# A change to a kernel

A Trainium2 kernel in raw Bass. Each change is traced through the code before it is run; then its result is given, and at the end why.

## The inputs

From the reference program:

~~~python
D_MODEL = 1024
BATCH = 1
SEQ = 512
DEPTH = 2
DEC_BATCH = 8
DEC_SEQ = 16
PAST_LEN = 512
CHUNK = 64
N_EVEN = (DEPTH + 1) // 2
N_ODD = DEPTH // 2
HEAD_DIM = 64
MIX_WIDTH = D_MODEL
FOX_WIDTH = MIX_WIDTH // 2
FOX_HEADS = FOX_WIDTH // HEAD_DIM
RW_WIDTH = MIX_WIDTH - FOX_WIDTH
RW_HEADS = RW_WIDTH // HEAD_DIM
W_LORA = 64
A_LORA = 64
G_LORA = 128
FOX_COLS = 3 * FOX_WIDTH + FOX_HEADS
RW_OFF_W = 3 * RW_WIDTH
RW_OFF_A = RW_OFF_W + W_LORA
RW_OFF_G = RW_OFF_A + A_LORA
RW_COLS = RW_OFF_G + G_LORA
EVEN_IN = FOX_COLS + RW_COLS
Q_BLOCK = 128
GM_CHUNK = 128
GM_GROUPS = 8
GM_WIDTH = D_MODEL
GM_GDIM = GM_WIDTH // GM_GROUPS
D_FF = 2816
FFN_RES_SCALE = 0.5
RMS_EPS = 1e-6
LN_EPS = 1e-5
GN_EPS = 64e-5
kernel_name = 'fox_rwkv7_gmlp_streaming_step'
~~~

The reference program's inputs, by name, type and shape:

~~~text
x_prompt: float32 [1, 512, 1024]
x_sample: float32 [8, 16, 1024]
cache_fox_k: float32 [1, 8, 512, 8, 64]
cache_fox_v: float32 [1, 8, 512, 8, 64]
cache_fox_logf: float32 [1, 8, 512, 8]
state_rwkv: float32 [1, 8, 8, 64, 64]
state_rwkv_shift: float32 [1, 8, 1, 1792]
norm_g: float32 [2, 6, 1024]
ffn_w_in: float32 [2, 2, 1024, 5632]
ffn_w_out: float32 [2, 2, 2816, 1024]
even_w_in: float32 [1, 1024, 3336]
fox_bf: float32 [1, 8]
rw_mu: float32 [1, 1792]
rw_w0: float32 [1, 512]
rw_w2: float32 [1, 64, 512]
rw_a0: float32 [1, 512]
rw_a2: float32 [1, 64, 512]
rw_g2: float32 [1, 128, 512]
rw_kk: float32 [1, 512]
rw_ka: float32 [1, 512]
rw_rk: float32 [1, 8, 64]
rw_ln_g: float32 [1, 512]
rw_ln_b: float32 [1, 512]
even_w_out: float32 [1, 1024, 1024]
gm_w_in: float32 [1, 1024, 2048]
gm_ln_g: float32 [1, 1024]
gm_ln_b: float32 [1, 1024]
gm_w_s: float32 [1, 8, 128, 128]
gm_b_s: float32 [1, 8, 128]
gm_w_out: float32 [1, 1024, 1024]
~~~

## The kernel

This version passes the check below. Parts that the changes do not touch are left out, as marked.

~~~python
import math
from contextlib import ExitStack
import concourse.bass as bass
from concourse import mybir
F32 = mybir.dt.float32
F32R = mybir.dt.float32r
ALU = mybir.AluOpType
ACT = mybir.ActivationFunctionType
AX = mybir.AxisListType.X
P = 128
D = 1024
KD = D // P
SEQ = 512
NSEQ, NEW = 8, 16
TT = SEQ // P + NSEQ * NEW // P
TOK = TT * P
HALF = TOK // 2
# ... lines 18 to 21 left out
FOXH, HEAD = 8, 64
FOXW = FOXH * HEAD
# ... lines 24 to 36 left out
def columns(table):
    at, out = 0, {}
# ... lines 39 to 96 left out
def step_counts(steps):
    at, n = {}, 0
# ... lines 99 to 107 left out
def before(stage, what):
    total = 0
    for name, counts in STAGES.items():
        if name == stage:
            return total
        total += counts[what]
    raise KeyError(stage)
def build(nc, io):
    ctx = ExitStack()
    with ctx:
        def sb(name, shape, dt=F32):
            return ctx.enter_context(nc.sbuf_tensor(name, shape, dt))
        def sem(name):
            return ctx.enter_context(nc.semaphore(name))
        x = sb("x", [P, TT, D])
        y = sb("y", [P, TT, D])
        act_hi = sb("act_hi", [P, KD, TOK], F32R)
        act_lo = sb("act_lo", [P, KD, TOK], F32R)
        with ExitStack() as gated_stage:
            u_bias = gated_stage.enter_context(nc.sbuf_tensor("u_bias", [P, KD, TOK], F32))
        pair_raw = [sb(f"pair_raw{i}", [P, KD, P]) for i in range(2)]
        with ExitStack() as states:
            state_raw, streams_state = (states.enter_context(nc.sbuf_tensor(n, [P, 4, NSEQ, HEAD], F32))
# ... lines 131 to 145 left out
        ident = sb("ident", [P, P])
# ... lines 147 to 157 left out
        with ExitStack() as even:
# ... lines 159 to 164 left out
            with ExitStack() as fox:
# ... lines 166 to 168 left out
                vtok = fb("vtok", [P, TT, FOXW])
                att_const = fb("att_const", [P, ATT_N])
                rmax, nmax = fb("rmax", [P, 8]), fb("nmax", [P, 8])
                esum, rsum = fb("esum", [P, 8]), fb("rsum", [P, 8])
# ... lines 173 to 179 left out
                q_blocks = pair_cols[:, :, :].rearrange("p b (k c) -> p b k c", k=4)
# ... lines 181 to 212 left out
        tri_ones, tri_streams, causal = (att[n] for n in ("tri_ones", "tri_streams", "causal"))
        yflat = y[:, :, :].rearrange("p t d -> p (t d)")
        ktok = yflat[:, 0:TT * FOXW].rearrange("p (t c) -> p t c", c=FOXW)
        last_rows = yflat[0:9, 2560:2560 + 14 * P]
        prev = [norm_buf[:, D * i:D * i + 1 + TOK] for i in range(2)]
# ... lines 218 to 224 stand in the diff
        kt_cache = [pair_raw[i][:, :, :].rearrange("p (a k) c -> p a (k c)", a=2) for i in range(2)]
        prob2, prob_t2 = xn_buf[:, 0:TOK], xn_buf[:, TOK:2 * TOK]
        c_all, out2 = xn_buf[0:NSEQ * FOXH, 2 * TOK:3 * TOK], xn_buf[:, 3 * TOK:3 * TOK + P]
        rwc = {n: rw_const[:, RWC_AT[n]] for n in RWC if "reset" not in n}
        two_heads, eye, stream_rows = (rwc[n] for n in ("two_heads", "eye", "stream_rows"))
        def level_mask(lv):
            return rwc["levels"][:, (lv - 1) * HEAD:lv * HEAD]
# ... lines 232 to 235 left out
        t2_prompt = yflat[:, 3584:4104].rearrange("p (n c) -> p n c", c=1 + HEAD)
# ... lines 237 to 243 left out
        raw0, raw1 = (pair_raw[i][:, :, :].rearrange("p k c -> p (k c)") for i in range(2))
# ... lines 245 to 250 left out
        ps = ctx.enter_context(nc.psum_tensor("ps", [P, 8, 512], F32))
# ... lines 252 to 257 left out
        s_pair_read = [sem("gate_read"), sem("up_read")]
# ... lines 259 to 278 left out
        s_store, s_rsp = sem("y_stored"), sem("prompt_state_stored")
        s_f_raw, s_f_hi, s_f_split, s_f_mm = (sem(n) for n in ("f_raw_loaded", "f_hi_written", "f_split", "f_products"))
        s_att_const, s_z, s_fa, s_logf = (sem(n) for n in ("att_const_loaded", "f_logits", "f_functions", "logf_done"))
        s_last, s_kt, s_kt_read = (sem(n) for n in ("last_cols_copied", "k_turned", "k_read"))
        s_mu0, s_mu, s_mx = sem("prev_zeroed"), sem("mu_rest_set"), [sem(f"prev{i}_scaled") for i in range(2)]
# ... lines 284 to 291 stand in the diff
        s_rwd, s_rwa, s_rwe, s_rwp = (sem(f"rw_{n}_steps") for n in ("dve", "act", "pe", "pool"))
        s_gm, s_ws0, s_wt, s_wt_read = (sem(n) for n in (
            "spatial_loaded", "ws_new_cleared", "spatial_turned", "spatial_read"))
        s_mean, s_vsq, s_vroot, s_vinv, s_offset, s_v, s_v_gain, s_v_new, s_new_v = (sem(n) for n in (
            "v_mean", "v_squares", "v_root", "v_inverse", "v_offset", "v_normalised", "new_v_times_gain", "new_v_done",
# ... lines 297 to 301 left out
        s_sel0, s_sel, s_qb0, s_qkn = (sem(n) for n in ("sel_all_cleared", "sel_all_set", "q_blocks_cleared", "qk_new_set"))
# ... lines 303 to 305 left out
        s_sc2, s_mn2, s_ex2, s_rs2, s_pt2, s_ptr2 = (sem(n + "2") for n in (
            "scores", "minimum", "exponentials", "row_sum_inverse", "prob_turned", "prob_t_read"))
# ... lines 308 to 316 left out
        def sp_pair(sp, n, src_of):
            for c in range(2):
                sp.wait_ge(s_pair_lo[c], n + 1)
                sp.dma_start(pair_raw[c][:, :, :], src_of(c)).then_inc(s_pair_raw[c], 16)
# ... lines 321 to 327 left out
        def act_split_pair(act, c, n):
            act.wait_ge(s_pair_raw[c], (n + 1) * 16)
            act.wait_ge(s_pair_mm[c], n + 1)
            act.activation(pair_hi[c][:, :, :], pair_raw[c][:, :, :], ACT.Copy).then_inc(s_pair_hi[c], 1)
        def dve_split_pair(dve, c, n):
            dve.wait_ge(s_pair_hi[c], n + 1)
            dve.tensor_tensor(pair_lo[c][:, :, :], pair_raw[c][:, :, :], pair_hi[c][:, :, :].bitcast(F32),
                              ALU.subtract).then_inc(s_pair_lo[c], 1)
        def ring(base):
            return 2 if base == before("even_in", 1) else RING
        def act_split_row(act, i, base, half_base):
# ... lines 339 to 349 left out
            act.activation(row_hi[i % n][:, :], raw, ACT.Copy).then_inc(s_row_hi, 1)
        def dve_split_row(dve, i, base):
# ... lines 352 to 356 left out
            dve.tensor_tensor(row_lo[i % n][:, :], raw, row_hi[i % n][:, :].bitcast(F32),
                              ALU.subtract).then_inc(s_row_lo, 1)
        def pe_pair(pe, n):
            for c in range(2):
                pe.wait_ge(s_pair_lo[c], n + 2)
                pe.wait_ge(s_pair_read[c], n + 1)
                for k in range(KD):
                    for w, a in ((pair_hi, act_hi), (pair_hi, act_lo), (pair_lo, act_hi)):
                        for h in range(2):
                            mm = pe.matmul(ps[:, 2 * c + h, 0:HALF], w[c][:, k, :],
                                           a[:, k, h * HALF:(h + 1) * HALF],
                                           start=(k == 0 and w is pair_hi and a is act_hi),
                                           stop=(k == KD - 1 and w is pair_lo))
                mm.then_inc(s_pair_mm[c], 1)
        def pe_first_pair(pe, n, m=None):
            for c in range(2):
                pe.wait_ge(s_pair_lo[c], n + 2)
                pe.wait_ge(s_pair_read[c], n + 1)
            for h in range(2):
                if m is not None:
                    pe.wait_ge(s_alo, 5 * m + (5 if h else 3))
                for c in range(2):
                    for k in range(KD):
                        if m is not None and h == 0 and (c, k) in TURN_AT:
                            pe_turn(pe, m, 3 + c)
                        for w, a in ((pair_hi, act_hi), (pair_hi, act_lo), (pair_lo, act_hi)):
                            mm = pe.matmul(ps[:, 2 * c + h, 0:HALF], w[c][:, k, :],
                                           a[:, k, h * HALF:(h + 1) * HALF],
                                           start=(k == 0 and w is pair_hi and a is act_hi),
# ... lines 386 to 402 left out
        def pe_rows(pe, kt, groups, base, group_base, left_hi, left_lo, left_ready, m=None, first=0, pairs_read=None):
            def products(g, k, t):
                row_products(pe, kt, base, left_hi, left_lo, g, k, t)
            for g in range(groups):
                by_row = kt - TAIL if m is not None and g == groups - 1 else kt
                for k in range(first if g == 0 else 0, by_row):
# ... lines 409 to 411 left out
                    for t in range(TT):
                        if k == 0 and g % 2 == 0 and t == 0:
                            pe.wait_ge(s_evict, (group_base + g) * TT + 1)
                        if k == 0 and g == 0 and t == TT - 1 and pairs_read is not None:
                            for h in range(2):
                                pe.wait_ge(s_pair_read[h], pairs_read)
# ... lines 418 to 485 left out
        def act_ffn(act, f, m):
            for c in range(FF_CHUNKS):
                n0, r0, h0, g0 = ffn_counts(f"ffn{f}", c)
                def tile(j, last):
# ... lines 490 to 493 left out
                    act.wait_ge(s_pair_read[1], n0 + j + 1)
                    act.activation(silu[:, :, :], wide(0), ACT.Silu).then_inc(s_pair_read[0], 1)
                    act.wait_ge(s_pair_read[1], n0 + j + 2)
                    act.activation(halves(hid_hi, j), hid[:, :, :], ACT.Copy).then_inc(s_hid_hi, 1)
# ... lines 498 to 510 left out
        def dve_ffn(dve, f):
            for c in range(FF_CHUNKS):
                n0, r0, h0, g0 = ffn_counts(f"ffn{f}", c)
                hb = hid_base(f, c)
                def tile(j, last):
# ... lines 516 to 518 left out
                    dve.wait_ge(s_pair_read[0], n0 + j + 2)
                    dve.wait_ge(s_hid_lo, hb + j + 1)
                    dve.tensor_tensor(hid[:, :, :], silu[:, :, :], wide(2), ALU.mult).then_inc(s_pair_read[1], 1)
                    dve.wait_ge(s_hid_hi, hb + j + 1)
                    dve.tensor_tensor(halves(hid_lo, j), hid[:, :, :], halves(hid_hi, j).bitcast(F32),
                                      ALU.subtract).then_inc(s_hid_lo, 1)
# ... lines 525 to 536 left out
                def evict(g, t):
# ... lines 538 to 542 left out
                    else:
                        dve.wait_ge(s_evict, g0 * TT + 1)
                        dve.tensor_tensor(dst, dst, ps[:, bank, :], ALU.add).then_inc(s_evict, 1)
# ... lines 546 to 570 left out
        def act_turned(act, m, t):
            act.wait_ge(s_tr, 5 * m + t + 1)
            b = TURN_BANKS[t]
            act.activation(act_hi[:, :, t * P:(t + 1) * P],
                           ps[:, b:b + 2, :].rearrange("p a (k c) -> p (a k) c", c=P), ACT.Copy).then_inc(s_ahi, 1)
# ... lines 576 to 616 left out
        def dve_turned(dve, m, t):
            dve.wait_ge(s_ahi, 5 * m + t + 1)
            b = TURN_BANKS[t]
            cols = slice(t * P, (t + 1) * P)
            dve.tensor_tensor(act_lo[:, :, cols],
                              ps[:, b:b + 2, :].rearrange("p a (k c) -> p (a k) c", c=P),
                              act_hi[:, :, cols].bitcast(F32), ALU.subtract).then_inc(s_alo, 1)
# ... lines 624 to 631 left out
        def dve_norm(dve, m, scale, evict):
            dve.wait_ge(s_sq[0], 10 * (m - 1) + TT)
            dve.tensor_scalar(stat[:, 7, :], stat[:, 0, :], 1 / D / scale ** 2, RMS_EPS / scale ** 2,
                              ALU.mult, ALU.add).then_inc(s_bias, 1)
            dve.wait_ge(s_gpost, 16 * m)
            for s in range(TT):
# ... lines 638 to 651 left out
                dve.scalar_tensor_tensor(out=x[:, s, :], in0=y[:, s, :], scalar=stat[:, 2, s:s + 1],
                                         in1=x[:, s, :], op0=ALU.mult, op1=ALU.add).then_inc(s_xnew, 1)
# ... lines 654 to 688 left out
        NQ, NQK, NRW = 2, 4, 7
        Q_SCALE = -(HEAD ** -0.5)
        ew_in = io["even_w_in"][0].rearrange("(k p) n -> p k n", p=P)
        def sp_even_in(sp):
# ... lines 693 to 695 left out
            sp.dma_start(bf_all[:, :], io["fox_bf"].broadcast_to([P, FOXH])).then_inc(s_f_raw, 16)
# ... lines 697 to 705 left out
            sp.dma_start(att_const[:, :], io["att_const"]).then_inc(s_att_const, 16)
# ... lines 707 to 712 left out
        def pe_even_in(pe):
# ... lines 714 to 717 left out
            pe.transpose(ps[:, 5, 128:240], shift_rows[:, :], ident[0:112, 0:112]).then_inc(s_par, 1)
# ... lines 719 to 721 left out
            for h in range(2):
                cols = slice(h * HALF, (h + 1) * HALF)
# ... lines 724 to 729 left out
            for h in range(2):
                pe.wait_ge(s_pair_read[h], n0 + NQK + NRW + 1)
# ... lines 732 to 737 left out
        def act_even_in(act):
            n0, r0, h0 = before("even_in", 0), before("even_in", 1), before("even_in", 1) // 2
            act.wait_ge(s_f_raw, 32)
            act.activation(f_hi[:, :, :], f_raw[:, :, :], ACT.Copy).then_inc(s_f_hi, 1)
            def tile(n, dst, last, scale=1.0):
# ... lines 743 to 745 left out
                act.activation(dst, wide(0), ACT.Copy, scale=scale).then_inc(s_pair_read[0], 1)
# ... lines 747 to 754 left out
            act.activation(par[:, 34:42], ps[:, 5, 34:42], ACT.Copy, scale=0.5).then_inc(s_par, 1)
# ... lines 756 to 760 left out
            for j in range(NRW):
                n = n0 + NQK + j
                for c in range(2):
                    i = 2 * j + c
                    act.wait_ge(s_pair_mm[c], n + 2)
                    if j:
                        act.wait_ge(s_pair_read[c], n + 1)
# ... lines 768 to 770 left out
                    act.activation(prev[c][:, SEQ:TOK].rearrange("p (s t) -> p s t", t=NEW)[:, :, 0], mu_shift[:, i, :],
                                   ACT.Copy).then_inc(s_mx[c], 1)
# ... lines 773 to 785 left out
        def dve_even_in(dve):
# ... lines 787 to 790 left out
            def tile(n, dst, last, scale=None):
# ... lines 792 to 794 left out
                if scale is None:
                    dve.tensor_copy(dst, wide(2)).then_inc(s_pair_read[1], 1)
                else:
                    dve.tensor_scalar(dst, wide(2), scale, None, ALU.mult).then_inc(s_pair_read[1], 1)
# ... lines 799 to 802 left out
            with dve.Fori(NQ, NQK) as j:
# ... lines 804 to 808 left out
            dve.tensor_scalar(mu_rest, par[:, 0:14], -1.0, 1.0, ALU.mult, ALU.add)
            dve.tensor_tensor(mu_shift, ps[:, 5, 128:240].rearrange("p (s i) -> p i s", s=NSEQ),
                              par[:, 0:14].rearrange("p (i o) -> p i o", o=1).broadcast_to([P, 14, NSEQ]),
                              ALU.mult).then_inc(s_mu, 1)
            dve.wait_ge(s_mu, 1)
            for j in range(NRW):
                n = n0 + NQK + j
                for c in range(2):
# ... lines 817 to 821 left out
                    dve.scalar_tensor_tensor(out=halves(rw, i), in0=wide(2 * c), scalar=mu_rest[:, i:i + 1],
                                             in1=prev[c][:, 0:TOK].rearrange("p (a b) -> p a b", a=2),
                                             op0=ALU.mult, op1=ALU.add).then_inc(s_pair_read[c], 1)
                    if j < NRW - 1:
# ... lines 826 to 832 left out
            dve.tensor_tensor(logf[:, :, :], ps[:, 1, 0:TT * FOXH].rearrange("p (t h) -> p t h", h=FOXH),
                              bf_all[:, :].rearrange("p (o h) -> p o h", o=1).broadcast_to([P, TT, FOXH]),
                              ALU.add).then_inc(s_z, 1)
            for k in range(2, KD):
                dve_split_row(dve, k, r0)
            for t in range(TT):
                wait_output(dve, 0, t, KD, r0, g0)
                dve.tensor_copy(vtok[:, t, :], ps[:, EVEN_BANKS[t], :]).then_inc(s_evict, 1)
            dve.wait_ge(s_fa, 3)
            dve.wait_ge(s_z, 1)
            dve.scalar_tensor_tensor(out=logf[:, :, :], in0=logf[:, :, :], scalar=0.0, in1=f_tmp[:, :, :],
                                     op0=ALU.min, op1=ALU.subtract).then_inc(s_logf, 1)
        def pe_even_outputs(pe):
            e0 = before("even_in", 2)
            pe.wait_ge(s_evict, (e0 + 1) * TT + 1)
            pe.wait_ge(s_z, 1)
            for t in range(TT):
                for p in range(4):
                    mm = pe.transpose(ps[:, t, p * P:(p + 1) * P], qk[:, 4 + p, t * P:(t + 1) * P], ident[:, :])
                mm.then_inc(s_kt, 1)
            for i in range(2 * NRW):
                if i == 12:
                    pe.wait_ge(s_kt_read, 1)
                mm = pe.transpose(ps[0:9, (5, 6, 7, 0)[i // 4], i % 4 * P:(i % 4 + 1) * P],
                                  last_cols[:, i, :], ident[:, :])
# ... lines 858 to 866 left out
        def sp_even_outputs(sp):
            sp.wait_ge(s_evict, (before("even_in", 2) + 1) * TT + 1)
            store(sp, io["fv_p"][0, 0].rearrange("(t p) h d -> p t (h d)", p=P), vtok[:, 0:4, :])
            store(sp, io["fv_s"][0].rearrange("s t h d -> (s t) (h d)"), vtok[:, 4, :])
# ... lines 871 to 879 left out
        def pe_prompt_c(pe):
            pe.wait_ge(s_att_const, 16)
# ... lines 882 to 887 left out
        def dve_prompt_c(dve):
            dve.wait_ge(s_c, 1)
            dve.tensor_copy(c8, ps[0:FOXH, 1, :]).then_inc(s_c8, 1)
            for h in range(1, FOXH, 2):
                dve.wait_ge(s_cr, h + 1)
                dve.tensor_copy(c_rows[:, h, :], ps[:, h, :]).then_inc(s_crd, 1)
        def pe_prompt_rows(pe):
            pe.wait_ge(s_hr, 1)
            pe.wait_ge(s_c8, 1)
            for h in range(FOXH):
                pe.matmul(ps[:, h, :], head_rows[0:FOXH, h, :], c8, start=True, stop=True).then_inc(s_cr, 1)
        def act_prompt_rows(act):
            for h in range(0, FOXH, 2):
                act.wait_ge(s_cr, h + 1)
                act.activation(c_rows[:, h, :], ps[:, h, :], ACT.Copy).then_inc(s_cra, 1)
# ... lines 903 to 916 stand in the diff
            exponentials(0)
# ... lines 918 to 925 stand in the diff
                if n < PSTEPS:
                    p, qt, kl, b = pstep(n)
                    act.wait_ge(s_pt, 2 * n + 1)
                    if n >= 1:
                        act.wait_ge(s_o, n)
                    act.activation(prob_t[0][:, 0:kl], ps[:, 4, 0:kl], ACT.Copy).then_inc(s_pta, 1)
        def dve_prompt(dve):
            def biased(n):
# ... lines 934 to 975 stand in the diff
                if n >= 2:
                    pe.wait_ge(s_bs, 2 * n - 2)
# ... lines 978 to 996 stand in the diff
                pe.wait_ge(s_pta, n + 1)
# ... lines 998 to 1009 stand in the diff
            for n in range(PSTEPS + 1):
                if n + 1 < PSTEPS:
                    scores(n + 1)
                if n >= 1:
# ... lines 1014 to 1019 stand in the diff
            for b in range(NSEQ):
                sp.dma_start(f_all[:, :, FOXH * b:FOXH * b + FOXH],
                             io["cache_fox_logf"][0, b].rearrange("(t p) h -> p t h", p=P)).then_inc(s_fall, 16)
            sp.wait_ge(s_store, sum(stores))
            sp.dma_start(new_mask, io["new_mask"].rearrange("p (b c) -> p b c", c=P)).then_inc(s_att_const, 16)
# ... lines 1025 to 1037 stand in the diff
                  .then_inc(s_vc[slot], 16)
        def pe_streams(pe):
            def keys(b):
                pe.wait_ge(s_kc[b % 2], 16 * (b // 2 + 1))
                if b:
                    pe.wait_ge(s_kta, b)
                    pe.wait_ge(s_ktd, b)
                for p in range(4):
                    if p == 2 and b >= 2:
                        turn_out(b - 2)
                    if p == 3 and b >= 2:
                        pe.wait_ge(s_on2, b - 1)
                    for k in range(4):
                        mm = pe.transpose(ps[:, p, k * P:(k + 1) * P], k_cache[b % 2][:, k, p * P:(p + 1) * P],
                                          ident[:, :])
                    if p % 2:
                        mm.then_inc(s_tk, 1)
            def forgets():
                pe.wait_ge(s_fall, 16 * NSEQ)
                rows = slice(0, NSEQ * FOXH)
# ... lines 1058 to 1064 left out
            def scores(b):
                pe.wait_ge(s_kta, b + 1)
                pe.wait_ge(s_ktd, b + 1)
                for p in range(4):
                    pe.matmul(ps[32 * p:32 * p + 32, 4, :], q_blocks[:, b, p, :], kt_cache[p // 2][:, p % 2, :],
                              start=True, stop=False, skip_group_check=True)
                for p in range(4):
                    pe.matmul(ps[32 * p:32 * p + 32, 5, 0:P], q_blocks[:, b, p, :], k_new[:, p, :],
# ... lines 1073 to 1076 left out
                pe.matmul(ps[:, 5, 0:P], ident[:, :], new_mask[:, b, :], start=False, stop=True,
                          skip_group_check=True).then_inc(s_sc2, 1)
            def turn(b):
# ... lines 1080 to 1083 left out
                for k in range(5):
                    mm = pe.transpose(flat[:, 6 * 512 + k * P:6 * 512 + (k + 1) * P], prob2[:, k * P:(k + 1) * P],
                                      ident[:, :])
                mm.then_inc(s_pt2, 1)
            def products(b):
                pe.wait_ge(s_ptr2, b + 1)
                pe.wait_ge(s_vc[b % 2], 16 * (b // 2 + 1))
                for k in range(5):
                    for p in range(4):
                        v = v_cache[b % 2][:, k, p * P:(p + 1) * P] if k < 4 else vtok[:, 4, p * P:(p + 1) * P]
# ... lines 1094 to 1096 left out
            def turn_out(b):
                pe.wait_ge(s_on2, b + 1)
                pe.transpose(ps[:, 7, P:2 * P], out2, ident[:, :]).then_inc(s_ot2, 1)
            pe.wait_ge(s_ol, PSTEPS)
            pe.wait_ge(s_att_const, 32)
# ... lines 1102 to 1106 left out
            scores(0)
            for b in range(NSEQ):
                if b + 1 < NSEQ:
                    keys(b + 1)
                else:
                    turn_out(b - 1)
                turn(b)
                if b + 1 < NSEQ:
                    scores(b + 1)
                products(b)
            turn_out(NSEQ - 1)
# ... lines 1118 to 1121 left out
        def act_streams(act):
            def keys(b):
# ... lines 1124 to 1126 left out
                act.activation(kt_cache[0], ps[:, 0:2, :], ACT.Copy).then_inc(s_kta, 1)
# ... lines 1128 to 1133 left out
            def turned(b):
# ... lines 1135 to 1137 left out
                act.activation(prob_t2[:, :], flat[:, 6 * 512:6 * 512 + TOK], ACT.Copy).then_inc(s_ptr2, 1)
            def outputs(b):
                act.wait_ge(s_ot2, b + 1)
                act.activation(diagonal(act_hi, 0, b), products(0), ACT.Copy)
                act.activation(diagonal(act_hi, 1, b), products(1), ACT.Copy).then_inc(s_oh2, 1)
            keys(0)
            act.wait_ge(s_call, 1)
            act.activation(c_all, flat[0:NSEQ * FOXH, 6 * 512:6 * 512 + TOK], ACT.Copy).then_inc(s_callr, 1)
# ... lines 1146 to 1155 left out
        def dve_streams(dve):
# ... lines 1157 to 1166 left out
            def scaled(b):
# ... lines 1168 to 1171 left out
                dve.tensor_scalar(out2, ps[:, 3, 0:P], rsum[:, 0:1], None, ALU.mult).then_inc(s_on2, 1)
            def total(b):
# ... lines 1174 to 1176 left out
                dve.reciprocal(rsum[:, 0:1], esum[:, 0:1]).then_inc(s_rs2, 1)
            def outputs(b):
                dve.wait_ge(s_oh2, b + 1)
                for h in range(2):
                    ins = dve.tensor_tensor(diagonal(act_lo, h, b), products(h), diagonal(act_hi, h, b).bitcast(F32),
                                            ALU.subtract)
# ... lines 1183 to 1196 left out
        def pool_fox_setup(pool):
            pool.wait_ge(s_xnew, 5)
            pool.memset(head_rows[0:FOXH, :, :], 0.0).then_inc(s_hr0, 1)
            pool.memset(sel_all[:, :, :], 0.0).then_inc(s_sel0, 1)
            pool.wait_ge(s_hr0, 1)
            pool.affine_select(out=head_rows[0:FOXH, :, :], in_=head_rows[0:FOXH, :, :], compare_op=ALU.not_equal,
                               fill=1.0, base=0, pattern=[[-1, FOXH], [0, P]], channel_multiplier=1).then_inc(s_hr, 1)
            pool.wait_ge(s_sel0, 1)
# ... lines 1205 to 1226 stand in the diff
            return v.rearrange("p (k o) -> p k o", o=1).broadcast_to([P, n, c])
        def same(v, n):
            return v.rearrange("p (o c) -> p o c", o=1).broadcast_to([P, n, v.shape[-1]])
        def head(j, h):
            return slice(P * j + HEAD * h, P * j + HEAD * h + HEAD)
        def part(n):
            return slice(HEAD * n, HEAD * n + HEAD)
        def columns_of(X):
            return slice(P * X, P * X + P)
# ... lines 1236 to 1298 left out
        def act_gate(act, X, step):
            act.wait_ge(s_rwe, E["lora_g", X])
            step(act.activation(gate[X % 3][:, :], ps[:, 6, :], ACT.Copy), "gate+")
# ... lines 1302 to 1304 left out
        def act_inverse(act, X, step):
            act.wait_ge(s_rwa, A["log", X])
            step(act.activation(t7, t7, ACT.Exp, scale=-0.5), "inverse+")
        def dve_kkr(dve, X, step):
            step(dve.tensor_tensor(F4(t6), mixed(X, 4, 8), stretch(p_kk, 4, P), ALU.mult), "kkr+")
        def dve_sig_g(dve, X, step):
            dve.wait_ge(s_rwa, A["tanh_g", X])
            step(dve.tensor_scalar(sig_g[:, :], sig_g[:, :], 0.5, 0.5, ALU.mult, ALU.add), "sig_g+")
        def dve_scan(dve, X, step):
            dve.wait_ge(s_rwa, A["sig_w", X])
            step(dve.tensor_scalar(t0, t0, DECAY, DECAY, ALU.mult, ALU.add), "e+")
            dve.wait_ge(s_rwd, V["e", X])
            step(dve.tensor_tensor_scan(t1, reset_s if X == LAST else reset_p, t0, 0.0, ALU.mult, ALU.add), "scan+")
        def dve_kmod(dve, X, step):
# ... lines 1319 to 1321 left out
            step(dve.scalar_tensor_tensor(out=F4(t8), in0=F4(t5), scalar=-1.0, in1=stretch(p_ka, 4, P),
                                          op0=ALU.add, op1=ALU.mult), "ka+")
            dve.wait_ge(s_rwd, V["ka", X])
            step(dve.scalar_tensor_tensor(out=F4(t8), in0=F4(t8), scalar=1.0, in1=mixed(X, 4, 8),
                                          op0=ALU.add, op1=ALU.mult), "kmod+")
# ... lines 1327 to 1339 left out
        def dve_abar(dve, X, step):
            t2, n = decays(X)
            dve.wait_ge(s_rwa, A["inverse", X])
# ... lines 1343 to 1631 left out
        def pe_rwkv_streams(pe):
# ... lines 1633 to 1655 left out
            for q in range(NSEQ):
                for j, h, hh in each_head():
                    at = 4 * 512 + 256 * j + 2 * NEW * q
# ... lines 1659 to 1844 left out
        def dve_yc(dve, X, step, bank, name):
            dve.wait_ge(s_rwe, E["mean", X])
            if 0 < X < LAST:
                dve.wait_ge(s_rwa, A["hi", X - 1])
                dve.wait_ge(s_rwd, V["lo", X - 1])
# ... lines 1850 to 2001 left out
        def sp_mixer_out(sp, stage, w, load_next, first=0, last=OUT_N * KD, ahead=LOAD_AHEAD):
# ... lines 2003 to 2039 left out
        def sp_gmlp(sp):
# ... lines 2041 to 2047 left out
            for b in range(NSEQ):
                at = slice(NEW * b, NEW * b + NEW)
                sp.dma_start(ws_new[at, :, at], io["gm_w_s"][0, :, 0:NEW, 0:NEW].rearrange("g t s -> t g s"))\
                  .then_inc(s_gm, 16)
                sp.dma_start(bs_new[:, :, at], io["gm_b_s"][0:1, :, 0:NEW]).then_inc(s_gm, 16)
            sp.dma_start(bs[:, :, :], io["gm_b_s"][0:1]).then_inc(s_gm, 16)
            sp.dma_start(ln_g[:, :], io["gm_ln_g"].broadcast_to([P, D])).then_inc(s_gm, 16)
            sp.dma_start(ln_b[:, :], io["gm_ln_b"].broadcast_to([P, D])).then_inc(s_gm, 16)
# ... lines 2056 to 2070 left out
        def pe_gmlp(pe):
# ... lines 2072 to 2119 left out
            for k in range(KD):
                pe.wait_ge(s_row_lo, r0 + k + 3)
                for t in range(TT):
                    if k == 0 and t == 0:
                        pe.wait_ge(s_evict, g0 * TT + 1)
                    if k == 0 and t == TT - 1:
                        for h in range(2):
                            pe.wait_ge(s_pair_read[h], n0 + N_GPAIR + 1)
# ... lines 2128 to 2155 left out
        def act_gmlp(act):
            n0, r0, g0 = (before("gm_in", i) for i in range(3))
            r1 = before("gm_out", 1)
            def tile(j, last):
                act.wait_ge(s_pair_read[1], n0 + j + 1)
                act.activation(warm[:, :], eps[:, 0:1], ACT.Gelu)
                for c in range(2):
# ... lines 2163 to 2165 left out
                    act.activation(halves(u_cols, 2 * j + c), wide(2 * c), ACT.Gelu).then_inc(s_pair_read[c], 1)
# ... lines 2167 to 2191 left out
            def hi(t):
                act.wait_ge(s_gated, t + 1)
                act.activation(act_hi[:, :, t * P:(t + 1) * P], gated[t % 2], ACT.Copy).then_inc(s_ghi, 1)
# ... lines 2195 to 2226 left out
        def dve_gmlp(dve):
# ... lines 2228 to 2266 left out
            for t in range(TT):
                cols = slice(t * P, (t + 1) * P)
# ... lines 2269 to 2272 left out
            def mean(t):
                dve.wait_ge(s_evict, (g0 + 1) * TT + t + 2)
                dve.tensor_scalar(ln_stat[:, 2, t:t + 1], ln_stat[:, 0, t:t + 1], ln_stat[:, 1, t:t + 1], -1 / D,
                                  ALU.add, ALU.mult).then_inc(s_mean, 1)
            def inverse(n, tiles):
                at = slice(tiles[0], tiles[-1] + 1)
                dve.wait_ge(s_vroot, n + 1)
                dve.reciprocal(ln_stat[:, 5, at], ln_stat[:, 4, at]).then_inc(s_vinv, 1)
                dve.wait_ge(s_mean, tiles[-1] + 1)
                dve.wait_ge(s_vinv, n + 1)
                dve.tensor_tensor(ln_stat[:, 6, at], ln_stat[:, 2, at], ln_stat[:, 5, at], ALU.mult).then_inc(s_offset, 1)
            def times_u(t):
                cols = slice(t * P, (t + 1) * P)
# ... lines 2286 to 2289 left out
                dve.tensor_tensor(gated[t % 2], u_cols[:, :, cols],
                                  flat[:, SPATIAL_BANK[t] * 512:SPATIAL_BANK[t] * 512 + 1024]
                                  .rearrange("p (g t) -> p g t", g=GROUPS), ALU.mult).then_inc(s_gu, 1)
            def plus_bias(t):
                cols = slice(t * P, (t + 1) * P)
                dve.wait_ge(s_gu, t + 1)
                dve.tensor_tensor(gated[t % 2], gated[t % 2], u_bias[:, :, cols], ALU.add).then_inc(s_gated, 1)
            def lo(t):
                cols = slice(t * P, (t + 1) * P)
                dve.wait_ge(s_ghi, t + 1)
                dve.tensor_tensor(act_lo[:, :, cols], gated[t % 2], act_hi[:, :, cols].bitcast(F32),
                                  ALU.subtract).then_inc(s_glo, 1)
            for t in FIRST:
                mean(t)
            inverse(0, FIRST)
# ... lines 2305 to 2309 left out
            lo(0)
# ... lines 2311 to 2313 left out
            inverse(1, SECOND)
            out_rows(3, 4)
            lo(1)
# ... lines 2317 to 2319 left out
            lo(2)
            plus_bias(3)
            times_u(4)
            lo(3)
            plus_bias(4)
            out_rows(5)
            lo(4)
# ... lines 2327 to 2330 left out
            dve.tensor_tensor(v_new, v_new, ln_b[:, :], ALU.add).then_inc(s_v_new, 1)
# ... lines 2332 to 2336 left out
        def _(sp):
# ... lines 2338 to 2343 left out
            sp_ffn(sp, 0, first_pair_of("even_in"))
# ... lines 2345 to 2370 left out
        def _(pool):
            pool.memset(ident[:, :], 0.0).then_inc(s_const, 1)
            pool.memset(eps[:, 0:1], RMS_EPS).then_inc(s_const, 1)
            pool.memset(eps[:, 2:3], GN_EPS)
            pool.memset(eps[:, 3:4], LN_EPS)
            pool.memset(ones[:, :], 1.0)
            pool.memset(eps[:, 1:2], 0.0).then_inc(s_const, 1)
            pool.wait_ge(s_const, 3)
            pool.affine_select(out=ident[:, :], in_=ident[:, :], compare_op=ALU.not_equal, fill=1.0,
# ... lines 2380 to 2386 stand in the diff
            pool_rwkv_streams(pool)
            for m in (2, 3, 4):
                pool_norm(pool, m)
            pool.wait_ge(s_xnew, 5 * 4)
            pool.memset(ws_new[:, :, :], 0.0).then_inc(s_ws0, 1)
# ... lines 2392 to 2394 left out
        def _(act):
            act.sem_inc(s_pair_read[0], 1)
# ... lines 2397 to 2410 left out
            act_norm(act, 2, 1, before("ffn1", 2))
            act_ffn(act, 1, 3)
            act_norm(act, 3, 0.5, before("ffn2", 2))
            act_ffn(act, 2, 4)
            act_norm(act, 4, 0.5, before("gm_in", 2))
            act_gmlp(act)
            act_mixer_out(act, "gm_out", 5, AHEAD)
            act_norm(act, 5, 1, before("ffn3", 2))
            act.wait_ge(s_new_v, 16)
            act_ffn(act, 3, 6)
            act_norm(act, 6, 0.5, before("end", 2))
        @block.vector
        def _(dve):
            dve.sem_inc(s_pair_lo[0], 1)
            dve.sem_inc(s_pair_lo[1], 1)
            dve.sem_inc(s_pair_read[1], 1)
# ... lines 2427 to 2448 left out
        def _(pe):
# ... lines 2450 to 2456 left out
            pe.wait_ge(s_last, 2 * NRW)
# ... lines 2458 to 2474 left out
OUTS = {"y_prompt": (1, SEQ, D), "y_sample": (NSEQ, NEW, D), "fk_p": (1, 1, SEQ, FOXH, HEAD),
        "fv_p": (1, 1, SEQ, FOXH, HEAD), "fl_p": (1, 1, SEQ, FOXH), "rs_p": (1, 1, FOXH, HEAD, HEAD),
        "rsh_p": (1, 1, 1, 14 * P), "fk_s": (1, NSEQ, NEW, FOXH, HEAD), "fv_s": (1, NSEQ, NEW, FOXH, HEAD),
        "fl_s": (1, NSEQ, NEW, FOXH), "rs_s": (1, NSEQ, FOXH, HEAD, HEAD), "rsh_s": (1, NSEQ, 1, 14 * P),
        "gv_s": (1, NSEQ, NEW, D)}
def att_constants():
# ... lines 2481 to 2485 left out
    c[:, ATT_AT["causal"]] = np.where(t <= s, 0, 1e30)
    new = [np.where((t // NEW == b) & (t % NEW <= s % NEW), 0, 1e30) for b in range(NSEQ)]
    return c, np.concatenate(new, 1).astype(np.float32)
def rw_constants():
    import numpy as np
    p, s, t = np.arange(P)[:, None], np.arange(P)[:, None] % HEAD, np.arange(HEAD)[None, :]
# ... lines 2492 to 2525 left out
~~~

## The check

Each version is built for the chip and then run in the instruction-level simulator with its race detector on. The run must end, and the outputs must be finite and agree with the reference within bounds. A version can fail by a data race, a semaphore race, a deadlock, NaN or inf, wrong values, a read of memory that it has not written, or a refusal by the build. The simulator fills memory that was never written with NaN and refuses most reads of bytes that still belong to an earlier tile.

## Change 1, to the kernel above

~~~diff
--- before.py
+++ after.py
@@ -218,7 +218,7 @@
         c_rows = norm_buf[:, :].rearrange("p (h c) -> p h c", c=SEQ)
         prob = [[xn_buf[:, 1024 * i + 512 * h:1024 * i + 512 * h + 512] for h in range(2)] for i in range(2)]
         prob_t = [pair_raw[h][:, 0:4, :].rearrange("p k c -> p (k c)") for h in range(2)]
-        sum_diag = [pair_raw[0][:, 4 + 2 * i:6 + 2 * i, :] for i in range(2)]
+        fox_out = [pair_raw[0][:, 4 + i, :] for i in range(2)]
         new_mask = yflat[:, 4096:5120].rearrange("p (b c) -> p b c", c=P)
         k_cache, v_cache = ([buf[:, 2048 * i:2048 * i + 2048].rearrange("p (a c) -> p a c", c=FOXW)
                              for buf in (yflat, norm_buf)] for i in range(2))
@@ -284,8 +284,9 @@
         s_c, s_c8 = sem("c_summed"), sem("c8_copied")
         s_hr0, s_hr = sem("head_rows_cleared"), sem("head_rows_set")
         s_cr, s_cra, s_crd = sem("c_rows"), sem("c_rows_by_act"), sem("c_rows_by_dve")
-        s_sc, s_bs, s_ex, s_rs, s_dg = (sem(n) for n in (
-            "scores", "scores_with_bias", "exponentials", "row_sum_inverse", "sum_diagonals"))
+        s_sc, s_bs, s_ex, s_rs, s_mask, s_on, s_ot = (sem(n) for n in (
+            "scores", "scores_with_bias", "exponentials", "row_sum_inverse", "diagonal_masked", "fox_normalised",
+            "fox_turned"))
         s_pt, s_pta, s_ptd, s_o, s_oh, s_ol = (sem(n) for n in (
             "prob_turned", "prob_t_by_act", "prob_t_by_dve", "fox_out", "fox_hi", "fox_lo"))
         s_rwc, s_parl, s_par, s_st = (sem(n) for n in ("rw_loaded", "rw_rows_loaded", "rw_parameters", "states_loaded"))
@@ -903,14 +904,14 @@
         PSTEPS = 16
         def pstep(n):
             p, qt = divmod(n, 4)
-            return p, qt, (qt + 1) * P, 2 * (n % 2)
+            return p, 3 - qt, (4 - qt) * P, 2 * (n % 2)
         def act_prompt(act):
             def exponentials(n):
                 p, qt, kl, b = pstep(n)
                 for h in range(2):
                     act.wait_ge(s_bs, 2 * n + h + 1)
                     if n >= 2:
-                        act.wait_ge(s_dg, n - 1)
+                        act.wait_ge(s_rs, n - 1)
                     act.activation(prob[n % 2][h][:, 0:kl], prob[n % 2][h][:, 0:kl], ACT.Exp,
                                    bias=nmax[:, b + h:b + h + 1], scale=-1.0,
                                    accum_out=esum[:, b + h:b + h + 1]).then_inc(s_ex, 1)
@@ -918,8 +919,8 @@
             for n in range(PSTEPS + 1):
                 if n >= 1:
                     p, qt, kl, b = pstep(n - 1)
-                    act.wait_ge(s_o, n)
-                    act.activation(act_hi[:, p, qt * P:(qt + 1) * P], ps[:, 6 + (n - 1) % 2, 0:P], ACT.Copy)\
+                    act.wait_ge(s_ot, n)
+                    act.activation(act_hi[:, p, qt * P:(qt + 1) * P], ps[:, 6 + (n - 1) % 2, P:2 * P], ACT.Copy)\
                        .then_inc(s_oh, 1)
                 if n + 1 < PSTEPS:
                     exponentials(n + 1)
@@ -934,42 +935,54 @@
                 p, qt, kl, b = pstep(n)
                 for h in range(2):
                     dve.wait_ge(s_sc, 2 * n + h + 1)
+                    dve.wait_ge(s_mask, n + 1)
                     if n >= 2:
                         dve.wait_ge(s_pt, 2 * (n - 1))
                     dve.tensor_tensor_reduce(out=prob[n % 2][h][:, 0:kl], in0=ps[:, b + h, 0:kl],
                                              in1=c_rows[:, 2 * p + h, 0:kl], scale=1.0, scalar=3e38,
                                              op0=ALU.add, op1=ALU.min,
                                              accum_out=nmax[:, b + h:b + h + 1]).then_inc(s_bs, 1)
-            def diagonals(n):
+            def inverse(n):
                 b = pstep(n)[3]
                 dve.wait_ge(s_ex, 2 * n + 2)
+                if n >= 2:
+                    dve.wait_ge(s_on, n - 1)
                 dve.reciprocal(rsum[:, b:b + 2], esum[:, b:b + 2]).then_inc(s_rs, 1)
+            def normalised(n):
+                b = pstep(n)[3]
+                dve.wait_ge(s_o, n + 1)
                 dve.wait_ge(s_rs, n + 1)
-                dve.tensor_tensor(sum_diag[n % 2], ident[:, :].rearrange("p (o c) -> p o c", o=1)
-                                  .broadcast_to([P, 2, P]),
-                                  rsum[:, b:b + 2].rearrange("p (h o) -> p h o", o=1).broadcast_to([P, 2, P]),
-                                  ALU.mult).then_inc(s_dg, 1)
+                if n >= 2:
+                    dve.wait_ge(s_ot, n - 1)
+                dve.tensor_tensor(fox_out[n % 2].rearrange("p (h c) -> p h c", h=2),
+                                  ps[:, 6 + n % 2, 0:P].rearrange("p (h c) -> p h c", h=2),
+                                  rsum[:, b:b + 2].rearrange("p (h o) -> p h o", o=1).broadcast_to([P, 2, HEAD]),
+                                  ALU.mult).then_inc(s_on, 1)
+            def lo(n):
+                p, qt, kl, b = pstep(n)
+                cols = slice(qt * P, (qt + 1) * P)
+                dve.wait_ge(s_oh, n + 1)
+                dve.tensor_tensor(act_lo[:, p, cols], ps[:, 6 + n % 2, P:2 * P],
+                                  act_hi[:, p, cols].bitcast(F32), ALU.subtract).then_inc(s_ol, 1)
             dve.wait_ge(s_cra, FOXH // 2)
             dve.wait_ge(s_crd, FOXH // 2)
             biased(0)
-            diagonals(0)
+            inverse(0)
             for n in range(PSTEPS + 1):
                 if n + 1 < PSTEPS:
                     biased(n + 1)
                 if n >= 1:
-                    p, qt, kl, b = pstep(n - 1)
-                    cols = slice(qt * P, (qt + 1) * P)
-                    dve.wait_ge(s_oh, n)
-                    dve.tensor_tensor(act_lo[:, p, cols], ps[:, 6 + (n - 1) % 2, 0:P],
-                                      act_hi[:, p, cols].bitcast(F32), ALU.subtract).then_inc(s_ol, 1)
+                    normalised(n - 1)
                 if n < PSTEPS:
                     p, qt, kl, b = pstep(n)
                     dve.wait_ge(s_pt, 2 * n + 2)
                     if n >= 1:
                         dve.wait_ge(s_o, n)
                     dve.tensor_copy(prob_t[1][:, 0:kl], ps[:, 5, 0:kl]).then_inc(s_ptd, 1)
+                if n >= 1:
+                    lo(n - 1)
                 if n + 1 < PSTEPS:
-                    diagonals(n + 1)
+                    inverse(n + 1)
         def pe_prompt(pe):
             def scores(n):
                 p, qt, kl, b = pstep(n)
@@ -978,19 +991,16 @@
                 for h in range(2):
                     rows = slice(64 * h, 64 * h + 64)
                     pe.matmul(ps[:, b + h, 0:kl], qk[rows, p, qt * P:(qt + 1) * P], qk[rows, 4 + p, 0:kl],
-                              start=True, stop=False)
-                for h in range(2):
-                    pe.matmul(ps[:, b + h, qt * P:kl], ident[:, :], causal, start=False, stop=True)\
-                      .then_inc(s_sc, 1)
+                              start=True, stop=True).then_inc(s_sc, 1)
             def turn(n):
                 p, qt, kl, b = pstep(n)
-                pe.wait_ge(s_dg, n + 1)
                 for h in range(2):
+                    pe.wait_ge(s_ex, 2 * n + h + 1)
                     if n:
                         pe.wait_ge(s_ptd if h else s_pta, n)
                     for k in range(qt + 1):
-                        mm = pe.matmul(ps[:, 4 + h, k * P:(k + 1) * P], prob[n % 2][h][:, k * P:(k + 1) * P],
-                                       sum_diag[n % 2][:, h, :], start=True, stop=True)
+                        mm = pe.transpose(ps[:, 4 + h, k * P:(k + 1) * P], prob[n % 2][h][:, k * P:(k + 1) * P],
+                                          ident[:, :])
                     mm.then_inc(s_pt, 1)
             def outputs(n):
                 p, qt, kl, b = pstep(n)
@@ -998,12 +1008,14 @@
                 pe.wait_ge(s_ptd, n + 1)
                 if n >= 2:
                     pe.wait_ge(s_ol, n - 1)
-                for k in range(qt + 1):
-                    for h in range(2):
-                        mm = pe.matmul(ps[64 * h:64 * h + 64, 6 + n % 2, 0:P],
-                                       vtok[:, k, p * P + 64 * h:p * P + 64 * h + 64],
-                                       prob_t[h][:, k * P:(k + 1) * P], start=(k == 0), stop=(k == qt))
+                for h in range(2):
+                    for k in range(qt + 1):
+                        mm = pe.matmul(ps[:, 6 + n % 2, 64 * h:64 * h + 64], prob_t[h][:, k * P:(k + 1) * P],
+                                       vtok[:, k, p * P + 64 * h:p * P + 64 * h + 64], start=(k == 0), stop=(k == qt))
                 mm.then_inc(s_o, 1)
+            def turn_out(n):
+                pe.wait_ge(s_on, n + 1)
+                pe.transpose(ps[:, 6 + n % 2, P:2 * P], fox_out[n % 2], ident[:, :]).then_inc(s_ot, 1)
             pe.wait_ge(s_cra, FOXH // 2)
             pe.wait_ge(s_crd, FOXH // 2)
             scores(0)
@@ -1014,6 +1026,8 @@
                     outputs(n - 1)
                 if n < PSTEPS:
                     turn(n)
+                if n >= 1:
+                    turn_out(n - 1)
         flat = ps[:, :, :].rearrange("p b c -> p (b c)")
         def sp_streams(sp):
             sp.wait_ge(s_par, 1)
@@ -1025,13 +1039,15 @@
             for b in range(NSEQ):
                 slot = b % 2
                 if b == 1:
-                    sp.wait_ge(s_ol, PSTEPS)
+                    sp.wait_ge(s_bs, PSTEPS)
                 if b == 2:
                     sp_rwkv_loads(sp)
                 if b >= 2:
                     sp.wait_ge(s_tk, 2 * (b - 1))
                 sp.dma_start(k_cache[slot], io["cache_fox_k"][0, b].rearrange("(t p) h d -> p t (h d)", p=P))\
                   .then_inc(s_kc[slot], 16)
+                if b == 1:
+                    sp.wait_ge(s_bs, 2 * PSTEPS)
                 if b >= 2:
                     sp.wait_ge(s_o2, b - 1)
                 sp.dma_start(v_cache[slot], io["cache_fox_v"][0, b].rearrange("(t p) h d -> p t (h d)", p=P))\
@@ -1205,22 +1221,45 @@
             sel = sel_all[:, :, :].rearrange("p b (h q) -> p b h q", q=NEW)
             pool.affine_select(out=sel, in_=sel, compare_op=ALU.not_equal, fill=1.0, base=0,
                                pattern=[[-FOXH, NSEQ], [-1, FOXH], [0, NEW]], channel_multiplier=1).then_inc(s_sel, 1)
-        def pool_streams(pool):
-            for c in range(2):
-                pool.wait_ge(s_pair_read[c], before("even_in", 0) + NQK + NRW + 1)
-            pool.wait_ge(s_cr, FOXH)
-            pool.memset(q_blocks, 0.0).then_inc(s_qb0, 1)
-            pool.wait_ge(s_qb0, 1)
-            for h in range(2):
+        def pool_prompt_and_streams(pool):
+            def mask(n):
+                p, qt, kl, b = pstep(n)
+                if n % 4:
+                    pool.wait_ge(s_bs, 2 * n)
+                if n % 4 == 0:
+                    pool.wait_ge(s_cra, p + 1)
+                    pool.wait_ge(s_crd, p + 1)
+                at = c_rows[:, 2 * p:2 * p + 2, qt * P:kl]
+                pool.tensor_tensor(at, at, same(causal, 2), ALU.add).then_inc(s_mask, 1)
+            def q_blocks_of(h):
                 rows = slice(64 * h, 64 * h + 64)
                 for p in range(4):
                     pool.tensor_copy(q_blocks[rows, :, p, NEW * h:NEW * h + NEW],
                                      qk[rows, p, SEQ:TOK].rearrange("p (b q) -> p b q", q=NEW)).then_inc(s_qb0, 1)
+            pool.wait_ge(s_att_const, 16)
+            for n in range(4):
+                mask(n)
+            for c in range(2):
+                pool.wait_ge(s_pair_read[c], before("even_in", 0) + NQK + NRW + 1)
+            pool.memset(q_blocks, 0.0).then_inc(s_qb0, 1)
+            mask(4)
+            mask(5)
+            pool.wait_ge(s_qb0, 1)
+            pool.wait_ge(s_mask, 6)
+            q_blocks_of(0)
+            pool.wait_ge(s_qb0, 5)
+            mask(6)
+            pool.wait_ge(s_mask, 7)
+            q_blocks_of(1)
             pool.wait_ge(s_qb0, 9)
+            mask(7)
+            mask(8)
             pool.wait_ge(s_logf, 1)
             pool.tensor_copy(logf_all[:, :].rearrange("p (b h) -> p b h", b=NSEQ),
                              logf[:, 4:5, :].broadcast_to([P, NSEQ, FOXH]))
             pool.tensor_copy(k_new, qk[:, 4:8, SEQ:TOK]).then_inc(s_qkn, 1)
+            for n in range(9, PSTEPS):
+                mask(n)
         F4 = lambda a: a.rearrange("p (k c) -> p k c", k=4)
         H8 = lambda a: a.rearrange("p (h c) -> p h c", h=8)
         def stretch(v, n, c):
@@ -2380,7 +2419,7 @@
                                base=0, pattern=[[-1, P]], channel_multiplier=1).then_inc(s_const, 1)
             pool_norm(pool, 1)
             pool_fox_setup(pool)
-            pool_streams(pool)
+            pool_prompt_and_streams(pool)
             pool_rwkv_first(pool)
             for X in range(4):
                 pool_rwkv_tile(pool, X)
~~~

### Trace

1. The diff, hunk by hunk.
- `sum_diag` gives way to `fox_out[i]`, blocks 4 and 5 of `pair_raw[0]`.
- `s_dg` goes; `s_mask`, `s_on`, `s_ot` come.
- `pstep` runs qt as 3, 2, 1, 0 (kl 512 down to 128). The `esum` guard becomes `s_rs`.
- The ScalarE copy to `act_hi` reads `ps[:, 6 + (n - 1) % 2, P:2 * P]` after `s_ot`.
- `dve_prompt`: a wait on `s_mask`; new `inverse`, `normalised`, `lo`.
- `pe_prompt`: no causal matmul; `turn` uses transposes; `outputs` swaps operands; new `turn_out`. Banks 0 to 7.
- `sp_streams`: `s_ol >= 16` becomes `s_bs >= 16` before the K load of b = 1 and `s_bs >= 32` before its V load.
- Pool: `mask(n)` adds `causal` into `c_rows`; the wait on `s_cr` goes.

2. Is the mask in `c_rows` right for each step? For p = 0, `mask(0)` writes columns 384:512 of rows 0 and 1, and `biased(0)` reads 0:512. `mask(1)` writes 256:384, and `biased(1)` reads 0:384, so the earlier masked block lies outside. `mask(3)` writes 0:128, read as 0:128. `mask(15)` does the same on rows 6 and 7. The sum is still score + c + causal. `mask(n)` with n % 4 nonzero waits `s_bs >= 2 * n`, the two reads of step n - 1 that cover its columns. `dve.wait_ge(s_mask, n + 1)` orders the read after the write. For n % 4 == 0, `s_cra >= p + 1` covers row 2p and `s_crd >= p + 1` row 2p + 1. Operands are SBUF only, `causal` follows `s_att_const >= 16`, and `same` is bound before the Pool block calls it. Closed.

3. Does dropping `pool.wait_ge(s_cr, FOXH)` expose the memset of `q_blocks`? The memset follows `mask(3)`, which waited `s_bs >= 6`. Those increments come after `dve.wait_ge(s_cra, FOXH // 2)` and `s_crd >= 4`; the fourth `s_crd` follows `dve.wait_ge(s_cr, 8)` at h = 7. The old order is inherited.

4. Counts on Pool. `s_qb0`: memset 1, `q_blocks_of(0)` to 5, `q_blocks_of(1)` to 9; the waits are 1, 5, 9, each placed before later increments are issued. `s_mask >= 6` follows masks 0 to 5, `>= 7` follows `mask(6)`. Total 16, and `biased(15)` needs 16. Masks 9 to 15 stand behind `s_logf >= 1`, set in `dve_even_in`, which waits on nothing of this stage in the printed lines.

5. Is there a cycle? Trip n, by engine. PE: `scores(n+1)`, `outputs(n-1)`, `turn(n)`, `turn_out(n-1)`. DVE: `biased(n+1)`, `normalised(n-1)`, copy(n), `lo(n-1)`, `inverse(n+1)`. ACT: hi(n-1), `exponentials(n+1)`, copy(n). Trip 0: `turn(0)` needs `s_ex` 1 and 2 from `exponentials(0)`. ACT runs `exponentials(1)` after `biased(1)`, which needs `s_mask >= 2`, given after `s_bs >= 2`. Trip 1: `outputs(0)` needs `s_pta`, `s_ptd >= 1`, both from trip 0. `turn(1)` needs `s_ex >= 4`, trip 0. `turn_out(0)` needs `s_on >= 1`: `biased(2)` needs `s_sc` 6, `s_pt >= 2`, `s_mask >= 3`, then `normalised(0)` needs `s_o >= 1`. ACT's hi(0) waits only for `turn_out(0)`. `exponentials(2)` needs `s_rs >= 1`. Trip 8: `outputs(7)` needs `s_ol >= 6`, `lo(5)` of trip 6. Trip 16: `outputs(15)`, `normalised(15)`, `turn_out(15)`, hi, `lo(15)` bring `s_ol` to 16. Every wait points backwards.

6. Banks 6 and 7. The Trainium skill, "PSUM — Partial Sum Buffer", says that two engines on one bank and quadrant collide even at different columns. Bank 6 + n % 2 sees this chain: `outputs(n)`, `s_o`, `normalised(n)`, `s_on`, `turn_out(n)`, `s_ot`, ScalarE hi, `s_oh`, `lo(n)`, `s_ol >= n + 1`, `outputs(n + 2)`. Each link is a wait. The same page warns that a `start` clears the written-bits of the whole bank. The loop is now `for h` outside `for k`: group 0 in columns 0:64 ends before group 1 starts in 64:128, and only bits are cleared, not data. `turn_out` writes 128:256 after both. No two groups are open together.

7. Banks 4 and 5, and `prob`. `turn(n)` waits `s_ex >= 2n + h + 1` for its input and `s_pta` or `s_ptd >= n` for the reader of the bank. `biased(n)` rewrites `prob[n % 2]` after `s_pt >= 2 * (n - 1)`, the end of `turn(n - 2)`. For n = 4 kl rises from 128 to 512; `turn(4)` writes all four blocks before they are copied. The `prob_t` copies wait `s_o >= n`. In `scores`, the row tiles 0:64 and 64:128 write banks b and b + 1, and each increment sits on its own matmul.

8. Statistics and `fox_out`. `inverse(n)` overwrites `rsum` after `s_on >= n - 1`, the read by `normalised(n - 2)`. `normalised` reads it after `s_rs >= n + 1`. `exponentials(n)` overwrites `esum` after `s_rs >= n - 1`. `fox_out[n % 2]` is written after `s_ot >= n - 1` and read after `s_on >= n + 1`. It is disjoint from `prob_t[0]`, blocks 0:4, and has one PSUM input. Values: `prob_t` is [key, query] as stationary, `vtok` [key, 64] moving, so the output is [query, 64 per head]; the factor `rsum` is per query partition; the transpose gives [feature, query], the old layout of `act_hi`.

9. The loads of b = 1. The comprehension unpacks over i: `k_cache` is `[yflat[:, 0:2048], norm_buf[:, 0:2048]]`, `v_cache` is the same pair at 2048:4096. Slot 1 therefore lies in `norm_buf`, which is `c_rows` with 512 columns a row. `k_cache[1]` covers rows 0 to 3. Rows 0 and 1 are read in steps 0 to 3, rows 2 and 3 in steps 4 to 7. `biased(7)` brings `s_bs` to 16, which is `PSTEPS`. `mask(7)` precedes `biased(7)` by `s_mask >= 8`. So `sp.wait_ge(s_bs, PSTEPS)` is exact. `v_cache[1]` covers rows 4 to 7, last read by `biased(15)`, `s_bs` = 32, after `mask(15)`: `2 * PSTEPS` is exact too.

10. What else stood behind the removed `s_ol >= 16` on SP? `sp_rwkv_loads(sp)` at b == 2 now follows only `s_bs >= 32`, while `turn(15)`, `outputs(15)` and `lo(15)` may still run and use `xn_buf`, `pair_raw`, `vtok`. Its body and destinations are left out. The loads for b >= 2 wait on `s_tk` and `s_o2`, which follow `pe.wait_ge(s_ol, PSTEPS)`. `pool_rwkv_first` now starts after `mask(15)`, later than before. ScalarE's write of `kt_cache[0]` over `fox_out` follows PE work behind the same `s_ol` wait, by a wait of its own that is left out.

11. Weighing. The printed lines show no fault: counts match, the chains on banks 6 and 7 are complete, and no cycle forms. The riskiest new access is the K load into `norm_buf[:, 0:2048]` while the prompt still runs; `sp.wait_ge(s_bs, PSTEPS)` closes it, since step 7 is the last to touch rows 0 to 3. The open point is `sp_rwkv_loads`, which would show as a data race. The forecast is a pass.

Verdict before the run: it passes the check (chance of passing: 77 in 100).

### Result

The version passed the check. It also gave the right result on a Trainium2 chip.

## Why change 1 passed

A near version failed with a data race:

~~~text
RaceCondition: Serialization hazard (Pool instruction with Q7 core 4 reading SBUF partitions 64-79 then Pool instruction with Q7 core 0 reading SBUF partitions 64-79): the earlier instruction is Pool instruction #33 and engine Pool is only synchronized with Pool instructions through #28 when the current instruction issues; two Q7 cores both reading, or both writing, the same 16 SBUF partitions at the same time can corrupt data and hang the Pool engine (seen on trn2 hardware). Make the Pool engine wait for the earlier instruction's completion before it issues the current one.
Earlier instruction:
[cut]
~~~

From that version to this one:

~~~diff
--- before.py
+++ after.py
@@ -1246,7 +1246,11 @@
             mask(5)
             pool.wait_ge(s_qb0, 1)
+            pool.wait_ge(s_mask, 6)
             q_blocks_of(0)
+            pool.wait_ge(s_qb0, 5)
             mask(6)
+            pool.wait_ge(s_mask, 7)
             q_blocks_of(1)
+            pool.wait_ge(s_qb0, 9)
             mask(7)
             mask(8)
@@ -1254,5 +1258,4 @@
             pool.tensor_copy(logf_all[:, :].rearrange("p (b h) -> p b h", b=NSEQ),
                              logf[:, 4:5, :].broadcast_to([P, NSEQ, FOXH]))
-            pool.wait_ge(s_qb0, 9)
             pool.tensor_copy(k_new, qk[:, 4:8, SEQ:TOK]).then_inc(s_qkn, 1)
             for n in range(9, PSTEPS):
~~~

The delicate place is the interleaving on Pool: `mask(n)` works on all 128 partitions, while `q_blocks_of(h)` copies only `rows = slice(64 * h, 64 * h + 64)`. The rule comes from the message: two Q7 cores must not read, or write, the same 16 SBUF partitions at once, so the later instruction must wait for the earlier one's completion. The message has core 4 and then core 0 reading partitions 64-79. Likely this is `mask(6)`, where core 4 reads partitions 64-79, followed by the first copy of `q_blocks_of(1)`, whose 64-partition operand starts at 64; the instructions are not named.

`pool.wait_ge(s_mask, 7)` is met only when masks 0 to 6 have completed, and it stands before that copy. `pool.wait_ge(s_qb0, 9)`, moved ahead of `mask(7)`, closes the reverse pair: one memset plus eight copies. `s_mask >= 6` and `s_qb0 >= 5` stand around `q_blocks_of(0)` the same way, though its 64-partition operands start at 0, where the same cores serve the same partitions as in `mask(n)`.

The Trainium skill, "GPSIMD Engine Reference", states that consecutive Pool instructions are no barrier between cores. On trn2 this has been seen to corrupt data and hang the engine, as the message says; no chip run of the near version is shown. In the old `pool_streams` nothing stood between the copies: the memset came before them, fenced by `s_qb0 >= 1`, and `s_qb0 >= 9` stood after them.

The trace in hindsight. Right outcome, but the deciding reason was missed: step 4 counted `s_qb0` 1, 5, 9 and `s_mask` 6, 7 correctly, yet treated them as counts and never asked what they prevent between Q7 cores. Steps 5, 6 and 9 closed the cycle, the banks and the b = 1 loads soundly.

Step 10's "starts after `mask(15)`, later than before" holds as issue order only: no printed wait for the completion of `mask(15)` stands before `pool_rwkv_first`, whose body is left out.

Steps 4 (`s_logf`) and 10 rested on left-out lines. The pass settles the doubt on `sp_rwkv_loads` for the race detector.

To carry over. When full-partition Pool instructions are interleaved with Pool instructions on a partition sub-range that starts at 64, such as 64:128, so that another Q7 core works on the same partitions, check that each switch between the two kinds has a wait for the earlier instruction's completion or an explicit drain, even where both only read.
